# A change to a kernel

A Trainium2 kernel in raw Bass. Each change is traced through the code before it is run; then its result is given, and at the end why.

## The inputs

From the reference program:

~~~python
D_MODEL = 1024
BATCH = 1
SEQ = 256
DEPTH = 2
N_A = DEPTH // 2
N_B = DEPTH - N_A
N_DENSE = (DEPTH + 1) // 2
N_MOE = DEPTH // 2
HEAD_DIM = 128
N_HEADS_A = D_MODEL // HEAD_DIM
N_KV_HEADS_A = 2
GROUP_A = N_HEADS_A // N_KV_HEADS_A
N_IDX_HEADS = 8
IDX_DIM = 64
MAX_TOPK = 256
N_HEADS_B = D_MODEL // HEAD_DIM
ROPE_THETA = 500000.0
ROT_FRAC = 4
Q_BLOCK = 128
NORM_EPS = 1e-6
D_FF = 2816
N_EXPERTS = 8
TOP_K_EXPERTS = 2
A_Q = N_HEADS_A * HEAD_DIM
A_K = N_KV_HEADS_A * HEAD_DIM
A_V = N_KV_HEADS_A * HEAD_DIM
A_QI = N_IDX_HEADS * IDX_DIM
A_KI = IDX_DIM
A_WI = N_IDX_HEADS
A_IN = A_Q + A_K + A_V + A_QI + A_KI + A_WI
A_SPLITS = (A_Q, A_Q + A_K, A_Q + A_K + A_V, A_Q + A_K + A_V + A_QI, A_Q + A_K + A_V + A_QI + A_KI)
KV_B = 2 * N_HEADS_B * HEAD_DIM
kernel_name = "yoco_dsa_stickbreaking_moe_block"
_drawn_inputs = setup_inputs
def setup_inputs(seed: int = 0) -> dict:
    key = jax.random.key(seed)
    ks = iter(jax.random.split(key, 32))
    def w(shape, fan_in):
        return jax.random.normal(next(ks), shape, jnp.float32) * (fan_in ** -0.5)
    def gain(shape):
        return 1.0 + 0.02 * jax.random.normal(next(ks), shape, jnp.float32)
    return {
        "x": jax.random.normal(next(ks), (BATCH, SEQ, D_MODEL), jnp.float32),
        "a_norm_w": gain((N_A, D_MODEL)),
        "a_w_in": w((N_A, D_MODEL, A_IN), D_MODEL),
        "a_q_norm_w": gain((N_A, HEAD_DIM)),
        "a_k_norm_w": gain((N_A, HEAD_DIM)),
        "a_w_out": w((N_A, A_Q, D_MODEL), A_Q),
        "kv_norm_w": gain((D_MODEL,)),
        "kv_w": w((D_MODEL, KV_B), D_MODEL),
        "b_norm_w": gain((N_B, D_MODEL)),
        "b_w_q": w((N_B, D_MODEL, N_HEADS_B * HEAD_DIM), D_MODEL),
        "b_w_out": w((N_B, N_HEADS_B * HEAD_DIM, D_MODEL), N_HEADS_B * HEAD_DIM),
        "ffn_norm_w": gain((DEPTH, D_MODEL)),
        "dense_w_gate_up": w((N_DENSE, D_MODEL, 2 * D_FF), D_MODEL),
        "dense_w_down": w((N_DENSE, D_FF, D_MODEL), D_FF),
        "moe_router_w": w((N_MOE, D_MODEL, N_EXPERTS), D_MODEL),
        "moe_w_gate_up": w((N_MOE, N_EXPERTS, D_MODEL, 2 * D_FF), D_MODEL),
        "moe_w_down": w((N_MOE, N_EXPERTS, D_FF, D_MODEL), D_FF),
    }
def setup_inputs(seed=0):
    import zlib
    import numpy as np
    out = dict(_drawn_inputs(seed))
    spreads = {}
    factors = {'a_q_norm_w': 3.475, 'a_k_norm_w': 3.697, 'kv_norm_w': 2.736, 'b_norm_w': 3.362}
    for name, (base, spread) in spreads.items():
        noise = np.random.default_rng([zlib.crc32(name.encode()), seed]).standard_normal(out[name].shape)
        drawn = base * np.exp(spread * noise) if base else spread * noise
        out[name] = __import__('jax').numpy.asarray(drawn.astype(out[name].dtype))
    for name, factor in factors.items():
        out[name] = (out[name] * factor).astype(out[name].dtype)
    return out
~~~

## The kernel

This version passes the check below. Parts that the changes do not touch are left out, as marked.

~~~python
import concourse.bass as bass
from concourse import mybir
from concourse.alu_op_type import AluOpType as ALU
from contextlib import ExitStack
P = 128
TOK = 256
NT = TOK // P
DM = 1024
KD = DM // P
HD = 128
NH = 8
NKV = 2
# ... lines 13 to 19 left out
STEPS = F // FSTEP
NEXP = 8
SLOTS = 96
CHUNKS = -(-TOK // SLOTS)
JOBS = NEXP * CHUNKS
RING = 4
# ... lines 26 to 43 left out
def program(nc, x, a_norm_w, a_w_in, a_q_norm_w, a_k_norm_w, a_w_out, kv_norm_w, kv_w, b_norm_w,
# ... lines 45 to 50 left out
    with ctx:
        def sb(name, shape, dt=f32):
            return ctx.enter_context(nc.sbuf_tensor(name, shape, dt))
        def sem(name):
            return ctx.enter_context(nc.semaphore(name))
        up_ring = sb("up_ring", [P, RING, 4096])
        dn_ring = sb("dn_ring", [P, RING, 2048])
        up_hi = sb("up_hi", [P, 2, 2048], f32r)
        up_lo = sb("up_lo", [P, 2, 2048], f32r)
        with nc.sbuf_tensor("uT_in", [P, KD, TOK], f32) as uT_in:
# ... lines 61 to 66 left out
        uT_hi = sb("uT_hi", [P, KD, TOK], f32r)
        uT_lo = sb("uT_lo", [P, KD, TOK], f32r)
        q_T = sb("q_T", [P, NH, TOK])
# ... lines 70 to 72 left out
        kT_a = sb("kT_a", [P, NKV, TOK])
# ... lines 74 to 89 left out
        rows_f = sb("rows_f", [P, 8, NT, NEXP])
# ... lines 91 to 93 left out
        u_rows = nc.dram_tensor("u_rows", (TOK, DM), f32, kind="Internal").ap()
        y_rows = nc.dram_tensor("y_rows", (JOBS * SLOTS, DM), f32, kind="Internal").ap()
        ident, before, upto = cst[:, K_ID:K_ID + P], cst[:, K_BEFORE:K_BEFORE + P], cst[:, K_UPTO:K_UPTO + P]
# ... lines 97 to 112 left out
        def take(n):
            at[0] += n
            assert at[0] <= RING * 2048
# ... lines 116 to 135 left out
        sp = [two_heads(v) for v in (work[:, 0:768], work[:, 768:1536], work[:, 1536:2304], take(768))]
# ... lines 137 to 149 left out
        m_pickT = work[0:SLOTS, 1792:1792 + TOK]
        q_flat = q_T[:, :, :].rearrange("p h t -> p (h t)")
        h_T = q_T
        route_T = work[0:NEXP, 0:TOK]
        m_y = q_flat[0:SLOTS, 0:DM]
# ... lines 155 to 159 left out
        y_second = up_ring[:, (T_MOE + 7) % RING, 0:NT * DM].rearrange("p (t c) -> p t c", t=NT)
        pair = [ctx.enter_context(nc.psum_tensor(f"pair{i}", [P, 1024], f32)) for i in range(4)]
# ... lines 162 to 165 left out
        bank = [pair[i // 2][:, 512 * (i % 2):512 * (i % 2) + 512] for i in range(8)]
# ... lines 167 to 172 left out
        up_in = [sem(f"up_in{s}") for s in range(RING)]
        dn_in = [sem(f"dn_in{s}") for s in range(RING)]
        up_h, up_l, up_used = sem("up_h"), sem("up_l"), sem("up_used")
        dn_h, dn_l, dn_used = sem("dn_h"), sem("dn_l"), sem("dn_used")
# ... lines 177 to 193 left out
        silu_done, hid_raw, hid_h, hid_l = sem("silu_done"), sem("hid_raw"), sem("hid_h"), sem("hid_l")
        bk_sb, bq_sb = sem("bk_sb"), sem("bq_sb")
        z_ps, z_abs, z_exp, z_log = sem("z_ps"), sem("z_abs"), sem("z_exp"), sem("z_log")
        sp_done, kept_ps, stick_done, stick_consts = sem("sp_done"), sem("kept_ps"), sem("stick_done"), sem("stick_consts")
        v_ps, v_sb = sem("v_ps"), sem("v_sb")
        hT_ps, hT_act, hT_dve = sem("hT_ps"), sem("hT_act"), sem("hT_dve")
        routeT_ps, routeT_act, routeT_dve, total_ps = sem("routeT_ps"), sem("routeT_act"), sem("routeT_dve"), sem("total_ps")
        route_ps, route_top, route_exp, sel_done = sem("route_ps"), sem("route_top"), sem("route_exp"), sem("sel_done")
        rank_ps, jobs_known = sem("rank_ps"), sem("jobs_known")
        first_gather, first_u_act, first_u_dve = sem("first_gather"), sem("first_u_act"), sem("first_u_dve")
        e_silu, e_raw, e_hT, e_hT_h = sem("e_silu"), sem("e_raw"), sem("e_hT"), sem("e_hT_h")
# ... lines 205 to 210 stand in the diff
        y_in_first = [sem(f"y_in_first{t}") for t in range(NT)]
        y_in_second = [sem(f"y_in_second{t}") for t in range(NT)]
        row_step = sem("row_step")
        u_ready, u_out, m_x_in, e_token_ps, e_token = (sem(n) for n in ("u_ready", "u_out", "m_x_in", "e_token_ps", "e_token"))
        block = ctx.enter_context(nc.Block())
        def up_tile(n, cols=512):
            return up_ring[:, n % RING, 0:KD * cols].rearrange("p (k c) -> p k c", k=KD)
        def index_tile(half):
            return up_ring[:, half, 0:4 * I_COLS].rearrange("p (k c) -> p k c", k=4)
        def ffn_up(s):
            return up_ring[:, s, :].rearrange("p (k g c) -> p k g c", k=KD, g=2)
        def ffn_dn(s):
            return dn_ring[:, s, :].rearrange("p (b n) -> p b n", b=2)
# ... lines 224 to 230 left out
        def up_arrived(n):
            return 16 * sum(2 if T_DENSE <= m < T_DENSE + STEPS or m in (T_IN + 2, T_IN + 4) else 1 for m in range(n % RING, n + 1, RING))
        def dn_arrived(n):
            return 16 * (n // RING + 1)
        def job_arrived(first, i, k, before_jobs, transfers):
            slot = [(first + j) % RING for j in range(STEPS)]
            return k * (16 * transfers * slot.count(slot[i])) + (before_jobs + 16 * transfers * slot[:i + 1].count(slot[i]))
        def job_up_arrived(i, k):
            last = max(n for n in range(T_MOE) if n % RING == (T_MOE + i) % RING)
            return job_arrived(T_MOE, i, k, up_arrived(last), 2)
        def job_dn_arrived(i, k):
            last = max(n for n in range(STEPS) if n % RING == (STEPS + i) % RING)
            return job_arrived(STEPS, i, k, dn_arrived(last), 1)
        def job_free(first, i, k):
            last_user = i - RING if i >= RING else max(range(i, STEPS, RING)) - STEPS
# ... lines 246 to 248 left out
        THIRD = SLOTS // 3
# ... lines 250 to 261 left out
        def job_piece(first, i, p, k):
            return k * (2 * STEPS) + (2 * (first + i) + p)
        def buffer(ring, n, cols):
            return ring[:, n % 2, 0:cols]
        def raw_piece(n, cols=512):
            tile, part = tile_part(n)
            return up_ring[:, tile % RING, 4 * cols * part:4 * cols * (part + 1)]
        def softmax_part(g):
            i0, n, t, ps = ((0, 4, 0, bank[4]), (0, 4, 1, pair[1]), (4, 2, 0, bank[5]), (4, 2, 1, bank[6]),
# ... lines 271 to 274 left out
        def _(sp):
            for t in range(NT):
                sp.dma_start(h[:, t, :], x[0, P * t:P * t + P, :]).then_inc(x_in[t], 16)
            def columns(n, w, *blocks):
                if n >= RING:
                    sp.wait_ge(*((up_used, 2 * (n - RING + 1)) if n - RING < T_OUT else (up_l, split_end(n - RING))))
                src = w.rearrange("(k p) c -> p k c", p=P)
                cols, at = sum(size for _, size in blocks), 0
                for c0, size in blocks:
                    sp.dma_start(up_tile(n, cols)[:, :, at:at + size], src[:, :, c0:c0 + size]).then_inc(up_in[n % RING], 16)
                    at += size
            for half, k0, k1, arrived in ((0, 0, 2, idx_first), (0, 2, 4, up_in[0]), (1, 0, 4, up_in[1])):
                rows = slice(512 * half + P * k0, 512 * half + P * k1)
                sp.dma_start(index_tile(half)[:, k0:k1, :],
                             a_w_in[0, rows, C_QI:C_QI + I_COLS].rearrange("(k p) c -> p k c", p=P)).then_inc(arrived, 16)
            sp.dma_start(cst[:, P:K_END], consts[:, P:K_END]).then_inc(consts_in, 16)
            for j in IN_TILES:
                columns(T_IN + j, a_w_in[0], *IN_TILES[j])
                if j == 2:
                    sp.dma_start(qk_w[:, 0, :], a_q_norm_w[0].partition_broadcast(P)).then_inc(qkw_in, 16)
                    sp.dma_start(qk_w[:, 1, :], a_k_norm_w[0].partition_broadcast(P)).then_inc(qkw_in, 16)
                    sp.dma_start(router[:, :, :], moe_router_w[0].rearrange("(k p) e -> p k e", p=P)).then_inc(router_in, 16)
# ... lines 297 to 300 left out
            for i in range(STEPS + DN_LATE):
                if i < STEPS:
                    n = T_DENSE + i
                    sp.wait_ge(*((up_used, 2 * (n - RING + 1)) if n - RING < T_OUT else (up_l, split_end(n - RING))))
                    for g in range(2):
                        sp.dma_start(ffn_up(n % RING)[:, :, g, :], dup[:, :, g, FSTEP * i:FSTEP * (i + 1)])\
                          .then_inc(up_in[n % RING], 16)
                m = i - DN_LATE
                if m == 0:
                    sp.wait_ge(o_ps, 2)
                if m >= RING:
                    sp.wait_ge(dn_l, 2 * (m - RING + 1))
                if m >= 0:
                    sp.dma_start(ffn_dn(m % RING), ddn[:, 2 * m:2 * m + 2, :]).then_inc(dn_in[m % RING], 16)
# ... lines 315 to 319 left out
            def expert_up(i, e):
                s = (T_MOE + i) % RING
                if i < STEPS - 1:
                    c = 512 * (i // 2)
                    for part in range(2):
                        src = eup[bass.ds(e, 1), :, 4 * part:4 * part + 4, i % 2, c:c + 512]
                        sp.dma_start(up_tile(T_MOE + i)[:, 4 * part:4 * part + 4, :], src.rearrange("e p k c -> (e p) k c"))\
                          .then_inc(up_in[s], 16)
                else:
                    for g in range(2):
                        src = eup[bass.ds(e, 1), :, :, g, FSTEP * i:FSTEP * (i + 1)]
                        sp.dma_start(ffn_up(s)[:, :, g, :], src.rearrange("e p k c -> (e p) k c")).then_inc(up_in[s], 16)
            def expert_dn(i, e):
                s = (STEPS + i) % RING
                src = edn[bass.ds(e, 1), :, 2 * i:2 * i + 2, :]
                sp.dma_start(ffn_dn(s), src.rearrange("e p b n -> (e p) b n")).then_inc(dn_in[s], 16)
            for i in range(RING):
                sp.wait_ge(up_l, split_end(T_MOE + i - RING))
                expert_up(i, 0)
                m = i - DN_LATE
                if m == 0:
                    sp.wait_ge(o_ps, 4)
                if m >= 0:
                    sp.wait_ge(dn_l, 2 * (STEPS + m - RING + 1))
                    expert_dn(m, 0)
            def job(k, e, next_e, last=False):
                for i in range(RING, STEPS + RING):
                    if i < STEPS or not last:
                        sp.wait_ge(up_used, job_free(T_MOE, i % STEPS, k + i // STEPS))
                        expert_up(i % STEPS, e if i < STEPS else next_e)
                    m = i - DN_LATE
                    if m < STEPS or not last:
                        sp.wait_ge(dn_used, job_free(STEPS, m % STEPS, k + m // STEPS))
                        expert_dn(m % STEPS, e if m < STEPS else next_e)
            with sp.Fori(0, NEXP - 1) as k:
                job(k, k, k + 1)
            sp.wait_ge(jobs_known, 1)
            last_job = sp.value_load(n_last_job[0:1, 0:1], min_val=NEXP - 1, max_val=JOBS - 1)
            with sp.If(last_job > NEXP - 1):
                for c in range(1, CHUNKS):
                    job(c * NEXP - 1, NEXP - 1, 0)
# ... lines 361 to 370 stand in the diff
        def _(pe):
            def uT_half(n, half):
                for b in (2 * half, 2 * half + 1):
                    for t in range(NT):
                        if b % 2 == 0:
                            pe.wait_ge(h_done, 4 * (n - 1) + NT * half + t + 1)
                        for k in (2 * b, 2 * b + 1):
                            c = 256 * (k % 2) + P * t
                            mm = pe.transpose(bank[uT_bank[n][b]][:, c:c + P], h[:, t, P * k:P * k + P], ident)
                    mm.then_inc(uT_ps, 1)
            def widened(n):
                pe.wait_ge(diag_done, n)
# ... lines 383 to 430 left out
            def project(j, t, ks=range(KD)):
                cols = sum(size for _, size in IN_TILES[j])
                if ks[0] == 0:
                    if t == 0:
                        pe.wait_ge(up_in[j % RING], up_arrived(j))
# ... lines 436 to 450 left out
            def index_scores(t, heads, first_bank):
                keys = P * (t + 1)
                for n, i in enumerate(heads):
                    part = slice(ID * (i % 2), ID * (i % 2) + ID)
# ... lines 455 to 484 left out
            def weighted_values(heads, p):
                for i in heads:
                    ps, v = pair[p][:, TOK * (i % 4):TOK * (i % 4) + TOK], slice(HD * (i // GROUP), HD * (i // GROUP) + HD)
                    pe.matmul(ps, v_raw[:, 0, v], probT[:, i, 0:TOK], start=True, stop=False)
                    mm = pe.matmul(ps[:, P:TOK], v_raw[:, 1, v], probT[:, i, TOK:TOK + P], start=False, stop=True)
# ... lines 490 to 564 left out
            def columns_tokens(n, p0, c0s, second_half=None):
                hi, lo = (buffer(b, n, 2048).rearrange("p (k c) -> p k c", k=4) for b in (up_hi, up_lo))
                for b, c0 in enumerate(c0s):
                    if b == 2 and second_half is not None:
                        second_half()
                    for j in range(4):
                        k = 4 * (n % 2) + j
                        mm = product(pair[p0][:, TOK * b:TOK * b + TOK], hi[:, j, c0:c0 + P], lo[:, j, c0:c0 + P],
# ... lines 573 to 585 left out
            def dense_dn(i):
                d_hi, d_lo = d_parts(i)
                for f in range(2):
# ... lines 589 to 593 left out
                    for t, half in ((0, 0), (1, 0), (0, 1), (1, 1)):
                            c = slice(512 * half, 512 * half + 512)
# ... lines 596 to 599 left out
                    mm.then_inc(dn_used, 1)
# ... lines 601 to 619 left out
            def sticks_z(j):
                if j == 3:
                    pe.wait_ge(stick_done, 1)
                for i in (2 * j, 2 * j + 1):
                    ps = bank[2 * (j % 3) + i % 2]
                    pe.matmul(ps[:, 0:TOK], kT_b[:, i, 0:P], q_T[:, i, :], start=True, stop=False, skip_group_check=True)
                    pe.matmul(ps[:, TOK:TOK + P], kT_b[:, i, P:TOK], q_T[:, i, P:TOK], start=False, stop=False, skip_group_check=True)
                    diagonal = ps[:, 0:2 * TOK].rearrange("p (b c) -> p b c", b=2)[:, :, 0:P]
# ... lines 628 to 630 left out
            def sticks_kept(j):
                pe.wait_ge(sp_done, j + 1)
                for i in range(2):
                    ps, src = bank[2 * (j % 3) + i], sp[j][:, i, :]
                    pe.matmul(ps[:, 0:TOK], upto, src[:, 0:TOK], start=False, stop=False, skip_group_check=True)
                    pe.matmul(ps[:, P:TOK], minus_ones, src[:, TOK:TOK + P], start=False, stop=False, skip_group_check=True)
                    mm = pe.matmul(ps[:, TOK:TOK + P], upto, src[:, TOK:TOK + P], start=False, stop=True, skip_group_check=True)
                mm.then_inc(kept_ps, 1)
            def weighted_heads(half, p):
                for i in range(4 * half, 4 * half + 4):
                    if i % 2 == 0:
                        pe.wait_ge(stick_done, i // 2 + 1)
                    ps = pair[p][:, TOK * (i % 4):TOK * (i % 4) + TOK]
                    pe.matmul(ps, v_b[:, 0, HD * i:HD * i + HD], att[:, i, 0:TOK], start=True, stop=False)
                    mm = pe.matmul(ps[:, P:TOK], v_b[:, 1, HD * i:HD * i + HD], att[:, i, TOK:TOK + P], start=False, stop=True)
# ... lines 646 to 762 left out
            def on_third(out, a, w, place, start, stop):
                return pe.matmul(out, a, w, start=start, stop=stop, tile_position=(0, THIRD * place), skip_group_check=True)
            def part_of(v, place):
                return v[THIRD * place:THIRD * place + THIRD, :]
            def expert_up(k, i, p):
                s = (T_MOE + i % STEPS) % RING
# ... lines 769 to 778 left out
                for j in range(4 * p, 4 * p + 4):
                    start, stop = j == 0, j == KD - 1
                    thirds = [m_u_now[:, SLOTS * j + THIRD * n:SLOTS * j + THIRD * n + THIRD] for n in range(3)]
                    if whole_tile(i):
                        w = up_tile(T_MOE + i % STEPS)[:, j, :]
                        for n in range(3):
                            on_third(part_of(ps, n)[:, 0:384], thirds[n], w[:, 0:384], n, start, stop)
                        for n in range(3):
                            mm = on_third(part_of(ps, 3)[:, P * n:P * n + P], thirds[n], w[:, 384:512], 3, start and n == 0, stop)
                    else:
                        w = ffn_up(s)[:, j, :, :]
                        for n in range(3):
                            on_third(part_of(ps, n)[:, 0:384].rearrange("p (g c) -> p g c", g=2), thirds[n], w[:, :, 0:192],
                                     n, start, stop)
                        for n in range(3):
                            out = part_of(ps, 3)[:, 0:384].rearrange("p (g c) -> p g c", g=2)[:, :, 64 * n:64 * n + 64]
                            mm = on_third(out, thirds[n], w[:, :, 192:256], 3, start and n == 0, stop)
# ... lines 796 to 799 left out
                    pe.wait_ge(e_hT_h, k * GROUPS + g)
                for f in range(3):
                    mm = pe.transpose(bank[6][:, P * f:P * f + P], m_hid[:, g % GROUPS % 2, P * f:P * f + P], ident)
                mm.then_inc(e_hT, 1)
            def hidden_third(i, f, n):
                block = 2 * (i % STEPS % 2) + f
                if block < 3:
                    return m_hT[:, block, THIRD * n:THIRD * n + THIRD]
                return m_hT[:, n, SLOTS:SLOTS + THIRD]
            def expert_dn(k, i):
                pe.wait_ge(dn_in[(STEPS + i % STEPS) % RING], job_dn_arrived(i % STEPS, k + i // STEPS))
                pe.wait_ge(e_hT_h, k * GROUPS + (GROUPS * (i // STEPS) + i % STEPS // 2 + 1))
# ... lines 812 to 829 stand in the diff
                    expert_up(k, i, 0)
                if g is not None and (g < GROUPS or not last):
                    hidden_T(k, g)
                if up:
                    expert_up(k, i, 1)
                if i == 6 and last:
                    pe.wait_ge(e_pick, k + 1)
                    pe.wait_ge(e_u, k + 1)
                    for t in range(NT):
                        mm = pe.transpose(bank[5][0:SLOTS, P * t:P * t + P], m_pick[:, t, :], ident)
                    mm.then_inc(e_pickT, 1)
                if i == 8 and not last:
                    gather(k + 1)
                if i == 5 and not last:
                    pe.wait_ge(e_u, k + 1)
                    slot_tokens(k + 1)
                if i >= DN_LATE and (i - DN_LATE < STEPS or not last):
                    expert_dn(k, i - DN_LATE)
            def job(k, last=False):
                for i in range(FIRST, STEPS + FIRST):
# ... lines 850 to 862 stand in the diff
            for k in range(NEXP - 1):
                job(k)
            pe.wait_ge(jobs_known, 1)
            last_job = pe.value_load(n_last_job[0:1, 0:1], min_val=NEXP - 1, max_val=JOBS - 1)
            with pe.If(last_job < NEXP):
                job(NEXP - 1, last=True)
                scatter_last(NEXP - 1)
            with pe.Else():
                with pe.Fori(NEXP - 1, JOBS - 1) as k:
                    job(k)
                job(last_job, last=True)
                scatter_last(last_job)
        @block.scalar
        def _(act):
# ... lines 877 to 880 left out
            def copy(out_, in_, scale=1.0):
                return act.activation(out_, in_, ACT.Copy, scale=scale)
            def up_piece(n, unsplit=0):
                tile, part = tile_part(n)
                if part == 0:
                    act.wait_ge(up_in[tile % RING], up_arrived(tile))
                if n >= 2 * T_IN + 6:
                    act.wait_ge(up_used, n - 3 if n in (2 * T_OUT, 2 * T_OUT + 1) else n - 1)
                copy(buffer(up_hi, n, 2048), raw_piece(n)).then_inc(up_h, 1 + unsplit)
            def dn_piece(n):
                if n % 2 == 0:
                    act.wait_ge(dn_in[(n // 2) % RING], dn_arrived(n // 2))
                if n >= 2:
                    act.wait_ge(dn_used, n - 1)
                copy(buffer(dn_hi, n, DM), ffn_dn((n // 2) % RING)[:, n % 2, :]).then_inc(dn_h, 1)
            def squares_half(n, half):
                for t in range(NT):
# ... lines 898 to 901 left out
                    c = slice(512 * half, 512 * half + 512)
# ... lines 903 to 913 left out
            def uT_half(n, half, norm):
                for b in (2 * half, 2 * half + 1):
                    act.wait_ge(uT_ps, 4 * n + b + 1)
                    for k in (2 * b, 2 * b + 1):
                        c = 256 * (k % 2)
                        e = copy(uT_hi[:, k, :], bank[uT_bank[n][b]][:, c:c + TOK], nw[:, KD * norm + k:KD * norm + k + 1])
                    e.then_inc(uT_h, 1)
            def output_part(n, ps):
                act.wait_ge(o_ps, n + 1)
                copy(uT_hi[:, 4 * (n % 2):4 * (n % 2) + 4, :], pair[ps][:, :].rearrange("p (i t) -> p i t", i=4)).then_inc(o_h, 1)
# ... lines 924 to 926 left out
            for b in (0, 2):
                act.wait_ge(uT_ps, b + 1)
                for k in (2 * b, 2 * b + 1):
                    c = 256 * (k % 2)
                    e = copy(uT_in[:, k, :], bank[uT_bank[0][b]][:, c:c + TOK], nw[:, KD * NORM_A + k:KD * NORM_A + k + 1])
# ... lines 932 to 935 left out
            def proj_copy(j, t):
                act.wait_ge(*((proj_ps, j - 1) if j < 4 and t == 0 else (up_used, 2 * j + t + 1)))
                cols = sum(size for _, size in IN_TILES[j])
                copy(in_rows[j][:, t, :], bank[(NT * j + t) % 4][:, 0:cols], rs[:, 0, t:t + 1]).then_inc(proj_sb, 1)
# ... lines 940 to 963 left out
            def heads_T(n, ps):
                act.wait_ge(qk_T, n + 1)
                dst = kT_a[:, :, :] if n == 0 else q_T[:, 2 * (n - 1):2 * n, :]
                copy(dst, ps.rearrange("p (i t) -> p i t", i=2)).then_inc(qk_T_sb, 1)
# ... lines 968 to 977 left out
            def weights_T(g):
                i0, n, _, ps, _ = softmax_part(g)
                act.wait_ge(probT_ps, g + 1)
                copy(probT[:, i0:i0 + n, P:], ps.rearrange("p (i s) -> p i s", i=n)).then_inc(probT_act, 1)
            act.wait_ge(uT_act, 2)
            act.wait_ge(uT_dve, 2)
            for half in range(2):
                c = slice(4 * half, 4 * half + 4)
                copy(uT_hi[:, c, :], uT_in[:, c, :]).then_inc(in_h, 1)
            up_piece(4)
            up_piece(5)
            for t in range(NT):
                act.wait_ge(up_used, 3 + t)
                act.wait_ge(rs_done, t + 1)
                for g in range(2):
                    copy(index_rows[:, t, I_HALF * g:I_HALF * g + I_HALF], bank[2 * t + g][:, 0:I_HALF], rs[:, 0, t:t + 1])\
                        .then_inc(proj_sb, 1)
            act.wait_ge(idx_T, 1)
            for n in range(2):
                copy(qiT[:, 2 * n:2 * n + 2, :], bank[4 + n].rearrange("p (j t) -> p j t", j=2)).then_inc(idx_T_sb, 1)
            copy(kiT, bank[6][:, 0:TOK]).then_inc(idx_T_sb, 1)
# ... lines 999 to 1047 left out
            for i in range(STEPS):
# ... lines 1049 to 1055 left out
                if 1 <= i < STEPS - 1:
                    act.wait_ge(dn_used, 2 * i)
                d_hi, d_lo = d_parts(i)
                copy(d_hi, d_raw[:, i % 2]).then_inc(hid_h, 1)
# ... lines 1060 to 1078 left out
            def abs_exp(j):
                act.wait_ge(z_ps, j + 1)
                act.activation(sp[j], both_banks(pair[j % 3]), ACT.Abs).then_inc(z_abs, 1)
                act.wait_ge(z_abs, j + 1)
                act.activation(sp[j], sp[j], ACT.Exp, scale=-1.0).then_inc(z_exp, 1)
            def log1p(j):
                act.wait_ge(z_exp, j + 1)
                act.activation(sp[j], sp[j], ACT.Ln, bias=1.0).then_inc(z_log, 1)
            def stick_weights(j):
                act.wait_ge(kept_ps, j + 1)
                act.activation(att[:, 2 * j:2 * j + 2, :], both_banks(pair[j % 3]), ACT.Exp).then_inc(stick_done, 1)
            def values_copy(half):
                for t in range(NT):
# ... lines 1092 to 1095 left out
                    copy(v_b[:, t, 512 * half:512 * half + 512], bank[6 + t], rs[:, 2, t:t + 1]).then_inc(v_sb, 1)
# ... lines 1097 to 1116 left out
            def stream_T(half):
                act.wait_ge(hT_ps, 2 * half + 1)
                copy(h_T[:, 4 * half:4 * half + 4, 0:P], bank[4 + 2 * half].rearrange("p (j c) -> p j c", j=4)).then_inc(hT_act, 1)
# ... lines 1120 to 1124 left out
            copy(route_T[:, 0:P], bank[0][0:NEXP, 0:P]).then_inc(routeT_act, 1)
            squares_half(3, 1)
            roots(3)
            for b, known in ((0, first_u_act), (2, e_u_now)):
                act.wait_ge(first_gather, b + 1)
                for k in (2 * b, 2 * b + 1):
                    c = slice(SLOTS * k, SLOTS * k + SLOTS)
                    e = copy(m_u_now[:, c], bank[gather_bank[b]][:, SLOTS * (k % 2):SLOTS * (k % 2) + SLOTS],
# ... lines 1133 to 1138 left out
            def gathered(k):
                act.wait_ge(e_u, k + 1)
                act.wait_ge(up_used, job_piece(T_MOE, 0, 0, k))
                copy(m_u_now, m_u).then_inc(e_u_now, 1)
            def silu_step(k, g):
                tile = STEPS * (g // GROUPS) + 2 * (g % GROUPS)
                act.wait_ge(up_used, job_piece(T_MOE, tile, 2, k))
                gate, v = bank[tile_bank[2 * (g % GROUPS) % 3]], m_hid[:, g % GROUPS % 2, :]
                if whole_group(g):
                    act.activation(v, gate[:, 0:384], ACT.Silu).then_inc(e_silu, 1)
                else:
                    act.activation(v[0:SLOTS, 0:192], gate[0:SLOTS, 0:192], ACT.Silu)
                    act.activation(v[SLOTS:P, :].rearrange("p (n c) -> p n c", n=3)[:, :, 64:128],
                                   gate[SLOTS:P, 0:192].rearrange("p (n c) -> p n c", n=3), ACT.Silu).then_inc(e_silu, 1)
            def hidden_step(k, g):
                act.wait_ge(e_hT, k * GROUPS + (g + 1))
                src = bank[6][:, 0:384].rearrange("p (f c) -> p f c", f=3)
                if whole_group(g):
                    copy(m_hT, src).then_inc(e_hT_h, 1)
                else:
                    copy(m_hT[:, 0, 0:SLOTS], src[:, 0, 0:SLOTS])
# ... lines 1160 to 1168 stand in the diff
                if i == STEPS and not last:
                    gathered(k + 1)
                if i == STEPS + 2:
                    result(k)
                g = silu_group(i)
                if g is not None and (g < GROUPS or not last):
                    silu_step(k, g)
                g = hidden_group(i)
                if g is not None and (g < GROUPS or not last):
                    hidden_step(k, g)
                if i == 7 and last:
                    act.wait_ge(e_pickT, 1)
                    copy(m_pickT, bank[5][0:SLOTS, 0:TOK]).then_inc(e_pickT_sb, 1)
# ... lines 1182 to 1196 left out
        def _(pool):
# ... lines 1198 to 1205 left out
            pool.memset(m_y, 0.0).then_inc(y_zero, 1)
            pool.wait_ge(y_zero, 1)
            pool.dma_start(y_rows[(NEXP - 1) * SLOTS:, :].rearrange("(j s) c -> s j c", s=SLOTS),
                           m_y.unsqueeze(1).to_broadcast([SLOTS, JOBS - NEXP + 1, DM])).then_inc(y_cleared, 16)
            pool.wait_ge(dn_used, 2 * STEPS)
# ... lines 1211 to 1218 left out
            def folded(v):
                for n in (4, 2, 1):
                    then_next(pool.tensor_tensor(v[:, :, 0:n], v[:, :, 0:n], v[:, :, n:2 * n], ALU.add))
# ... lines 1222 to 1231 left out
            row, second, first_row, second_row, gate1, gate2, kept, spare = (rows_f[:, j] for j in range(8))
            then_next(pool.tensor_tensor(row, rank, expert_row, ALU.add))
            for c in range(1, CHUNKS):
                then_next(pool.tensor_scalar(spare, rank, SLOTS * c - NO_SLOT, float((NEXP - 1) * SLOTS), ALU.is_ge, ALU.mult))
                then_next(pool.tensor_tensor(row, row, spare, ALU.add))
# ... lines 1237 to 1244 left out
            then_next(pool.tensor_scalar(spare[:, 0, 0:1], misc[:, 0, 6:7], float(SLOTS), float((NEXP - 1) * SLOTS) - NO_SLOT,
                                         ALU.mult, ALU.add))
# ... lines 1247 to 1250 left out
            then_next(pool.tensor_tensor(second_row, second_row, first_row, ALU.add))
            then_next(pool.tensor_scalar(rows_i[:, 0, :].unsqueeze(2), first_row, NO_SLOT, None, ALU.add))
            then_next(pool.tensor_scalar(rows_i[:, 1, :].unsqueeze(2), second_row, NO_SLOT, None, ALU.add))
            def save(k):
# ... lines 1255 to 1259 left out
                pool.wait_ge(e_y_act, k + 2)
                pool.wait_ge(e_y_dve, k + 2)
                pool.dma_start(y_rows[bass.ds(k * SLOTS, SLOTS), :], m_y).then_inc(y_out, 16)
# ... lines 1263 to 1277 left out
            pool.wait_ge(up_used, job_piece(T_MOE, 7, 2, last_job))
# ... lines 1279 to 1284 left out
        def _(dve):
            marks = [0]
            def mark(ins):
                marks[0] += 1
                ins.then_inc(dve_chain, 1)
                return marks[0]
            def reads(n):
                dve.wait_ge(dve_chain, n)
            def rstd(n, t):
                dve.wait_ge(sumsq, 4 * n + NT + t + 1)
                dve.scalar_tensor_tensor(rs[:, n, t:t + 1], mean_sq[:, n, t, 0:1], EPS, mean_sq[:, n, t, 1:2], ALU.add, ALU.add)\
# ... lines 1296 to 1298 left out
            def diagonal(n):
                for t in range(NT):
                    reads(mark(rstd(n, t)))
                    last = dve.tensor_scalar(rs_diag[:, P * t:P * t + P], ident, rs[:, n, t:t + 1], None, ALU.mult)
                last.then_inc(diag_done, 1)
            def widen(n):
                dve.wait_ge(wide_ps, n)
                if n == 2:
                    dve.tensor_scalar(rs_wide[:, 0, :], bank[7][:, 0:TOK], SCALE, None, ALU.mult)
                dve.tensor_copy(rs_wide[:, n - 1, :], bank[(6, 7)[n - 1]][:, 0:TOK]).then_inc(wide_done, 1)
# ... lines 1309 to 1312 left out
            def dn_piece(n):
                dve.wait_ge(dn_h, n + 1)
                dve.tensor_tensor(buffer(dn_lo, n, DM), ffn_dn((n // 2) % RING)[:, n % 2, :],
                                  buffer(dn_hi, n, DM).bitcast(f32), ALU.subtract).then_inc(dn_l, 1)
            def uT_half(m, n, half, norm):
                for b in (2 * half, 2 * half + 1):
                    dve.wait_ge(uT_h, 4 * (m - 1) + b + 1)
                    for k in (2 * b, 2 * b + 1):
                        c = 256 * (k % 2)
                        last = dve.scalar_tensor_tensor(uT_lo[:, k, :], bank[uT_bank[n][b]][:, c:c + TOK],
# ... lines 1323 to 1325 left out
            def output_part(n, ps):
                dve.wait_ge(o_h, n + 1)
                c = slice(4 * (n % 2), 4 * (n % 2) + 4)
                dve.tensor_tensor(uT_lo[:, c, :], pair[ps][:, :].rearrange("p (i t) -> p i t", i=4),
                                  uT_hi[:, c, :].bitcast(f32), ALU.subtract).then_inc(o_l, 1)
            def add_half(tile0, first_bank, res0, half):
                for t in range(NT):
# ... lines 1333 to 1336 left out
                    c = slice(512 * half, 512 * half + 512)
                    dve.tensor_tensor(h[:, t, c], h[:, t, c], bank[first_bank + 2 * half + t], ALU.add).then_inc(h_done, 1)
            def rope(v, half, tables):
# ... lines 1340 to 1348 left out
                reads(mark(dve.tensor_tensor(t4, x1, s1, ALU.mult)))
                dve.tensor_tensor(x1, t1, t2, ALU.subtract)
                return dve.tensor_tensor(x2, t3, t4, ALU.add)
# ... lines 1352 to 1361 left out
            for b in (1, 3):
                dve.wait_ge(uT_ps, b + 1)
                for k in (2 * b, 2 * b + 1):
                    c = 256 * (k % 2)
                    last = dve.tensor_scalar(uT_in[:, k, :], bank[uT_bank[0][b]][:, c:c + TOK],
# ... lines 1367 to 1370 left out
            for half in range(2):
                c = slice(4 * half, 4 * half + 4)
# ... lines 1373 to 1378 left out
            reads(mark(rope_heads(index_rows[:, :, 0:C_WI - C_QI], ID, index_tables)))
# ... lines 1380 to 1387 left out
            def add_score(t, i):
                if i:
                    reads(done[t])
                done[t] = mark(dve.scalar_tensor_tensor(score[t], rel[t][:, i, :], w_idx[:, t, i:i + 1],
                                                        masks[t] if i == 0 else score[t], ALU.mult, ALU.add))
            def take_eight():
                for t in range(NT):
                    reads(done[t])
                    done[t] = mark(dve.max(top8[:, t, :], score[t]))
                for t in range(NT):
                    reads(done[t])
                    done[t] = mark(dve.match_replace(score[t], top8[:, t, :], score[t], TAKEN))
# ... lines 1400 to 1422 left out
            reads(mark(last))
            reads(mark(rope_heads(k_raw, HD, key_tables)))
# ... lines 1425 to 1432 left out
            for t in range(NT):
                reads(done[t])
                done[t] = mark(dve.tensor_scalar(bias[t], score[t], 0.5 * (TAKEN + NOT_CAUSAL), MASKED, ALU.is_ge, ALU.mult))
            for t in range(NT):
                reads(done[t])
# ... lines 1438 to 1446 left out
            def row_maxima(g):
# ... lines 1448 to 1451 left out
                reads(mark(dve.tensor_reduce(soft[:, 0, r:r + n], ps.rearrange("p (i s) -> p i s", i=n), AX.X, ALU.max, negate=True)))
                dve.tensor_tensor(soft[:, 0, r:r + n], soft[:, 0, r:r + n], qk_rs[:, t, i0:i0 + n], ALU.mult).then_inc(rowmax_done, 1)
            def normalise(g):
# ... lines 1455 to 1457 left out
                reads(mark(dve.reciprocal(soft[:, 2, r:r + n], soft[:, 1, r:r + n])))
# ... lines 1459 to 1493 left out
            for i in range(STEPS):
# ... lines 1495 to 1500 left out
                gate, up = (pair[i % 2][:, :].rearrange("p (f c) -> p f c", f=2)[:, :, TOK * g:TOK * g + TOK] for g in range(2))
# ... lines 1502 to 1504 left out
                dve.tensor_tensor(d_silu[:, i % 2], gate, rs_wide[:, 0:1, :].to_broadcast([P, 2, TOK]), ALU.mult)\
# ... lines 1506 to 1516 left out
            for half in range(2):
                for t in range(NT):
                    c = slice(512 * half, 512 * half + 512)
                    if (t, half) != (1, 1):
                        dve.wait_ge(down_done, NT * half + t + 1)
                    else:
                        dve.wait_ge(dn_used, 2 * STEPS)
                    dve.scalar_tensor_tensor(h[:, t, c], bank[4 + 2 * t + half], rs[:, 1, t:t + 1], h[:, t, c],
                                             ALU.mult, ALU.add).then_inc(h_done, 1)
# ... lines 1526 to 1531 left out
            def scaled_heads(dst, ps, factor=1):
                return dve.tensor_tensor(dst, ps[:, :].rearrange("p (i t) -> p i t", i=4),
                                         rs_wide[:, factor:factor + 1, :].to_broadcast([P, 4, TOK]), ALU.mult)
# ... lines 1535 to 1537 left out
            scaled_heads(q_T[:, 0:4, :], pair[bq_pair[0]]).then_inc(bq_sb, 1)
# ... lines 1539 to 1543 left out
            scaled_heads(q_T[:, 4:8, :], pair[bq_pair[1]]).then_inc(bq_sb, 1)
# ... lines 1545 to 1547 left out
            scaled_heads(kT_b[:, 0:4, :], pair[bk_pair[0]], 0).then_inc(bk_sb, 1)
# ... lines 1549 to 1551 left out
            scaled_heads(kT_b[:, 4:8, :], pair[bk_pair[1]], 0).then_inc(bk_sb, 1)
# ... lines 1553 to 1555 left out
            def softplus(j):
                dve.wait_ge(z_log, j + 1)
                dve.scalar_tensor_tensor(sp[j], both_banks(pair[j % 3]), 0.0, sp[j], ALU.max, ALU.add).then_inc(sp_done, 1)
# ... lines 1559 to 1571 left out
            def stream_T(half):
                dve.wait_ge(hT_ps, 2 * half + 2)
                dve.tensor_copy(h_T[:, 4 * half:4 * half + 4, P:TOK], bank[5 + 2 * half].rearrange("p (j c) -> p j c", j=4))\
                   .then_inc(hT_dve, 1)
            dve.memset(slot_of[:, :, JOBS:JOBS + 1], NO_SLOT).then_inc(e_y_act, 1)
            dve.memset(gate_of[:, :, 0:1], 0.0).then_inc(e_y_dve, 1)
# ... lines 1578 to 1584 left out
            dve.tensor_copy(route_T[:, P:TOK], bank[2][0:NEXP, 0:P]).then_inc(routeT_dve, 1)
            dve.wait_ge(route_ps, 1)
            reads(mark(dve.tensor_copy(lg, bank[1][:, 0:NT * NEXP].rearrange("p (t e) -> p t e", t=NT))))
            for t in range(NT):
                last = dve.max(top8[:, t, :], lg[:, t, :])
            reads(mark(last))
# ... lines 1591 to 1593 left out
            reads(mark(dve.tensor_tensor(eq, lg, second.to_broadcast(wide), ALU.is_equal)))
            for t in range(NT):
                dve.tensor_tensor_scan(rank[:, t, :], ones[:, 0:NEXP], eq[:, t, :], 0.0, ALU.mult, ALU.add)
            reads(mark(dve.tensor_scalar(misc[:, :, 1:2], misc[:, :, 0:1], -1.0, 2.0, ALU.mult, ALU.add)))
            reads(mark(dve.tensor_tensor(fits, rank, misc[:, :, 1:2].to_broadcast(wide), ALU.is_le)))
            reads(mark(dve.tensor_tensor(fits, fits, eq, ALU.mult)))
            dve.tensor_tensor(routed, fits, gt, ALU.add).then_inc(sel_done, 1)
            for t in range(NT):
                last = rstd(3, t)
            reads(mark(last))
# ... lines 1604 to 1606 left out
            reads(mark(dve.tensor_scalar(rank, ranks, -NO_SLOT, None, ALU.add)))
            reads(mark(dve.tensor_tensor(rank, rank, routed, ALU.mult)))
# ... lines 1609 to 1615 left out
            slots = [dve.tensor_scalar(slot_of[:, :, NEXP * c:NEXP * (c + 1)], rank, NO_SLOT - SLOTS * c, None, ALU.add)
                     for c in range(CHUNKS)]
            reads(mark(slots[-1]))
# ... lines 1619 to 1622 left out
            def first_slots(b):
                dve.wait_ge(*((first_gather, b + 1) if b < 3 else (e_gather, 1)))
                for k in (2 * b, 2 * b + 1):
                    c = slice(SLOTS * k, SLOTS * k + SLOTS)
# ... lines 1627 to 1630 left out
            dve.wait_ge(total_ps, 1)
            dve.tensor_reduce(misc[:, 0, 5:6], bank[1][:, 2 * NEXP:3 * NEXP], AX.X, ALU.max)
            for t in range(NT):
                last = dve.tensor_scalar(misc[:, t, 2:3], first[:, t, :], rs[:, 3, t:t + 1], -1.0, ALU.mult, ALU.mult)
            last.then_inc(route_top, 1)
            first_slots(3)
            def gathered(k):
                dve.wait_ge(e_gather, k + 1)
                dve.wait_ge(e_u_now, k)
                w = nw[:, KD * NORM_F1:KD * (NORM_F1 + 1)].rearrange("p (b j) -> p b j", b=2).unsqueeze(3)\
                    .to_broadcast([P, 2, 4, SLOTS])
                src = pair[2][:, :].rearrange("p (b c) -> p b c", b=2)[:, :, 0:4 * SLOTS].rearrange("p b (j c) -> p b j c", j=4)
                dve.tensor_tensor(m_u.rearrange("p (b j c) -> p b j c", b=2, j=4), src, w, ALU.mult).then_inc(e_u, 1)
# ... lines 1644 to 1653 stand in the diff
                tile = STEPS * (g // GROUPS) + 2 * (g % GROUPS)
                dve.wait_ge(e_silu, k * GROUPS + (g + 1))
                v = m_hid[:, g % GROUPS % 2, :]
                if whole_group(g):
                    dve.wait_ge(up_used, job_piece(T_MOE, tile + 1, 2, k))
                    dve.tensor_tensor(v, v, bank[tile_bank[(tile + 1) % STEPS % 3]][:, 0:384], ALU.mult).then_inc(e_raw, 1)
                else:
                    up = bank[tile_bank[tile % STEPS % 3]]
                    dve.tensor_tensor(v[0:SLOTS, 0:192], v[0:SLOTS, 0:192], up[0:SLOTS, 192:384], ALU.mult)
                    rest = v[SLOTS:P, :].rearrange("p (n c) -> p n c", n=3)[:, :, 64:128]
                    dve.tensor_tensor(rest, rest, up[SLOTS:P, 192:384].rearrange("p (n c) -> p n c", n=3), ALU.mult).then_inc(e_raw, 1)
            def result(k):
                dve.wait_ge(dn_used, job_piece(STEPS, STEPS, 0, k))
                dve.wait_ge(y_saved, k + 1)
                dve.tensor_copy(m_y[:, 512:768], bank[3][0:SLOTS, 0:256])
                dve.tensor_copy(m_y[64:96, 768:1024], bank[3][96:128, 0:256]).then_inc(e_y_dve, 1)
# ... lines 1670 to 1691 left out
            def late_routing():
# ... lines 1693 to 1695 left out
                reads(mark(dve.tensor_scalar(misc[:, 0, 6:7], misc[:, 0, 5:6], float(SLOTS), float(JOBS - NEXP),
                                             ALU.is_gt, ALU.mult)))
                for t in range(NT):
                    dve.tensor_tensor_scan(rows_f[:, 1, t, :], ones[:, 0:NEXP], routed[:, t, :], 0.0, ALU.mult, ALU.add)
                dve.tensor_scalar(n_last_job[:, :], misc[:, 0, 6:7], float(NEXP - 1), None, ALU.add).then_inc(e_u, 1)
                dve.wait_ge(route_exp, 1)
                reads(mark(dve.tensor_tensor(ex, ex, routed, ALU.mult)))
                reads(mark(dve.tensor_reduce(misc[:, :, 3:4], ex, AX.X, ALU.add)))
                reads(mark(dve.reciprocal(misc[:, :, 4:5], misc[:, :, 3:4])))
                reads(mark(dve.tensor_tensor(gate, ex, misc[:, :, 4:5].to_broadcast(wide), ALU.mult)))
# ... lines 1706 to 1719 left out
            add_scattered(last_job, 0)
            add_scattered(last_job, 1)
def shape_constants():
# ... lines 1723 to 1736 left out
    angle = np.arange(TOK, dtype=np.float32)[:, None] * inv.astype(np.float32)[None, :]
# ... lines 1738 to 1743 left out
def kernel(**inputs):
# ... lines 1745 to 1752 left out
    args.append(nc.dram_tensor("out_0", (1, TOK, DM), mybir.dt.float32, kind="ExternalOutput").ap())
    program(nc, *args)
    return run_bass_kernel_spmd(nc, [arrays], core_ids=[0]).results[0]["out_0"]
~~~

## The check

Each version is built for the chip and then run in the instruction-level simulator with its race detector on. The run must end, and the outputs must be finite and agree with the reference within bounds. A version can fail by a data race, a semaphore race, a deadlock, NaN or inf, wrong values, a read of memory that it has not written, or a refusal by the build. The simulator fills memory that was never written with NaN and refuses most reads of bytes that still belong to an earlier tile.

## Change 1, to the kernel above

~~~diff
--- before.py
+++ after.py
@@ -205,6 +205,7 @@
         e_y_act, e_y_dve = sem("e_y_act"), sem("e_y_dve")
         e_pick, e_pickT, e_pickT_sb = sem("e_pick"), sem("e_pickT"), sem("e_pickT_sb")
         e_gather, e_u, e_u_now = sem("e_gather"), sem("e_u"), sem("e_u_now")
+        e_y_left = sem("e_y_left")
         e_scatter, e_added, out_done = sem("e_scatter"), sem("e_added"), sem("out_done")
         y_out, y_saved, tick_done, tick_last = sem("y_out"), sem("y_saved"), sem("tick_done"), sem("tick_last")
         y_zero, y_cleared = sem("y_zero"), sem("y_cleared")
@@ -361,10 +362,10 @@
                     with sp.Fori(0, NEXP - 1) as e:
                         job(e + c * NEXP, e, e + 1)
             job(last_job, NEXP - 1, None, last=True)
-            for t in range(NT):
-                for half in range(2):
+            for half in range(2):
+                for t in range(NT):
                     c = slice(512 * half, 512 * half + 512)
-                    sp.wait_ge(e_added, 2 * t + half + 1)
+                    sp.wait_ge(e_added, NT * half + t + 1)
                     sp.dma_start(out[0, P * t:P * t + P, c], h[:, t, c]).then_inc(out_done, 16)
             sp.wait_ge(out_done, 16 * 2 * NT)
         @block.tensor
@@ -812,18 +813,30 @@
                 if i % STEPS == 0:
                     pe.wait_ge(e_y_act, k + (i // STEPS + 1))
                     pe.wait_ge(e_y_dve, k + (i // STEPS + 1))
-                y = pair[1]
-                for f in range(2):
-                    w = ffn_dn((STEPS + i % STEPS) % RING)[:, f, :]
+                w = ffn_dn((STEPS + i % STEPS) % RING)
+                thirds = [[hidden_third(i, f, n) for n in range(3)] for f in range(2)]
+                def left(f):
                     start, stop = i % STEPS == 0 and f == 0, i % STEPS == STEPS - 1 and f == 1
-                    thirds = [hidden_third(i, f, n) for n in range(3)]
                     for n in range(3):
-                        on_third(part_of(y, n)[:, 0:512], thirds[n], w[:, 0:512], n, start, stop)
+                        on_third(part_of(bank[2], n), thirds[f][n], w[:, f, 0:512], n, start, stop)
                     for n in range(2):
-                        on_third(part_of(y, 3)[:, 256 * n:256 * n + 256], thirds[n], w[:, 768:1024], 3, start and n == 0, stop)
+                        mm = on_third(part_of(bank[2], 3)[:, 256 * n:256 * n + 256], thirds[f][n], w[:, f, 768:1024], 3,
+                                      start and n == 0, stop)
+                    return mm
+                def right(f):
+                    start, stop = i % STEPS == 0 and f == 0, i % STEPS == STEPS - 1 and f == 1
                     for n in range(3):
-                        on_third(part_of(y, n)[:, 512:768], thirds[n], w[:, 512:768], n, start, stop)
-                    on_third(part_of(y, 3)[:, 512:768], thirds[2], w[:, 768:1024], 3, start, stop).then_inc(dn_used, 1)
+                        on_third(part_of(bank[3], n)[:, 0:256], thirds[f][n], w[:, f, 512:768], n, start, stop)
+                    return on_third(part_of(bank[3], 3)[:, 0:256], thirds[f][2], w[:, f, 768:1024], 3, start, stop)
+                if i % STEPS < STEPS - 1:
+                    for f in range(2):
+                        left(f)
+                        right(f).then_inc(dn_used, 1)
+                else:
+                    left(0)
+                    left(1).then_inc(dn_used, 1)
+                    right(0)
+                    right(1).then_inc(dn_used, 1)
             def iteration(k, i, last=False):
                 up, g = i < STEPS or not last, hidden_group(i)
                 if up:
@@ -850,13 +863,15 @@
                     iteration(k, i, last)
             def scatter_last(k):
                 pe.wait_ge(e_pickT_sb, 1)
-                for half in range(2):
-                    pe.wait_ge((e_y_act, e_y_dve)[half], k + 2)
-                    c = slice(512 * half, 512 * half + 512)
-                    pe.matmul(pair[2][:, c], m_pickT[:, 0:P], m_y[:, c], start=True, stop=True).then_inc(e_scatter, 1)
-                for half in range(2):
-                    c = slice(512 * half, 512 * half + 512)
-                    pe.matmul(pair[0][:, c], m_pickT[:, P:TOK], m_y[:, c], start=True, stop=True).then_inc(e_scatter, 1)
+                pe.wait_ge(e_y_left, k + 1)
+                for t in range(NT):
+                    pe.matmul((pair[2], pair[0])[t][:, 0:512], m_pickT[:, P * t:P * t + P], m_y[:, 0:512], start=True, stop=True)\
+                      .then_inc(e_scatter, 1)
+                pe.wait_ge(e_y_act, k + 2)
+                pe.wait_ge(e_y_dve, k + 2)
+                for t in range(NT):
+                    pe.matmul((pair[2], pair[0])[t][:, 512:1024], m_pickT[:, P * t:P * t + P], m_y[:, 512:1024], start=True, stop=True)\
+                      .then_inc(e_scatter, 1)
             gather_first()
             for i in range(FIRST):
                 iteration(0, i)
@@ -1160,9 +1175,9 @@
                     copy(m_hT[0:64, 1, 0:SLOTS], src[0:64, 1, 0:SLOTS])
                     copy(m_hT[64:128, 1, 0:SLOTS].rearrange("p (n c) -> p n c", n=3), src[64:128, :, SLOTS:P]).then_inc(e_hT_h, 1)
             def result(k):
-                act.wait_ge(dn_used, job_piece(STEPS, STEPS, 0, k))
+                act.wait_ge(dn_used, job_piece(STEPS, STEPS - 1, 1, k))
                 act.wait_ge(y_saved, k + 1)
-                copy(m_y[:, 0:512], bank[2][0:SLOTS, :])
+                copy(m_y[:, 0:512], bank[2][0:SLOTS, :]).then_inc(e_y_left, 1)
                 copy(m_y[0:32, 768:1024], bank[2][96:128, 0:256])
                 copy(m_y[32:64, 768:1024], bank[2][96:128, 256:512]).then_inc(e_y_act, 1)
             def iteration(k, i, last=False):
@@ -1644,10 +1659,10 @@
             def add_saved(rows_in, rows, which, t):
                 dve.wait_ge(rows_in[t], 16)
                 dve.scalar_tensor_tensor(h[:, t, :], rows[:, t, :], rows_f[:, which, t, 0:1], h[:, t, :], ALU.mult, ALU.add)
-            def add_scattered(k, t):
-                for half in range(2):
+            def add_scattered(k, half):
+                for t in range(NT):
                     c = slice(512 * half, 512 * half + 512)
-                    dve.wait_ge(e_scatter, 2 * t + half + 1)
+                    dve.wait_ge(e_scatter, NT * half + t + 1)
                     dve.scalar_tensor_tensor(h[:, t, c], (pair[2], pair[0])[t][:, c], gate_of[:, t, bass.ds(k + 1, 1)], h[:, t, c],
                                              ALU.mult, ALU.add).then_inc(e_added, 1)
             def multiply_step(k, g):
~~~

### Trace

**Step 1. The hunks, in order.**
- Semaphores: `e_y_left` is added.
- SP: the output DMAs loop half outer and t inner, and wait on `e_added` at `NT * half + t + 1`.
- PE `expert_dn`: the products go to `bank[2]` (`left`) and `bank[3]` (`right`). The last tile runs left(0), left(1), inc, right(0), right(1), inc on `dn_used`.
- PE `scatter_last`: left halves for both t come after `e_y_left`, right halves after `e_y_act` and `e_y_dve`. It writes `pair[2]` and `pair[0]` and increments `e_scatter`.
- ACT `result`: the `dn_used` threshold changes, and the first copy increments `e_y_left`.
- DVE `add_scattered`: the parameter is now `half`, t is the inner loop, and the `e_scatter` waits are renumbered.

**Step 2. `e_y_left`: values.** Its only incrementer is ACT's `copy(m_y[:, 0:512], ...)`, once per `result`. It starts at 0, so result(0) makes 1 and result(k) makes k+1. PE waits for `k + 1`. By contrast `e_y_act` gets one extra increment from `dve.memset(slot_of...)`, hence `k + 2` there. With k = 7 the waits are 8 and 9. In the Else branch k is the register `last_job`, and the expression has the same form as the existing `k + 2` wait. One incrementer, one waiter: the counts agree.

**Step 3. Does `expert_dn` compute the same sums?** `ffn_dn` yields [P, 2, 1024], so `w[:, f, 0:512]` is the old `w[:, 0:512]`. `bank[2]` is `pair[1][:, 0:512]` and `bank[3]` is `pair[1][:, 512:1024]`, so `bank[3][..., 0:256]` is the old 512:768.

Start flags, tile 0, f = 0: quadrants 0 to 2 of bank 2 each get one starting matmul. Quadrant 3 starts with n = 0 on columns 0:256, then n = 1 without start on columns 256:512, whose bits were just cleared, so it overwrites. Bank 3 starts each quadrant once. By the Trainium skill's PSUM page, a start clears one bank times the written quadrants, so bank 3's start cannot touch bank 2's sums.

Middle tile 5: no start or stop, order left(0), right(0), inc, left(1), right(1), inc, as before. Last tile (STEPS - 1): start is false throughout, so regrouping only changes which bank is visited when. Each bank still gets f = 0, then f = 1. The values are unchanged.

**Step 4. Does the first increment of the last tile mislead anyone?** Each tile still gives two increments, so totals stay at 2 * STEPS per job. At the last tile the first increment no longer says that the f = 0 weights are spent, since right(0) reads them later. A ring refill needs both blocks of the tile, and `expert_dn` on SP loads both with one DMA after `job_free`. The body of `job_free` is partly left out (lines 246 to 248). A slot holding both f blocks had to be fully read before the change as well, which takes the second increment, and that one still follows right(1).

What of `m_hT`? ACT overwrites it in `hidden_step` after `e_hT`, which PE increments on a later transpose. The Trainium skill's tensor-engine page says matmuls start and complete in program order, so every dn matmul issued before that transpose has finished. This suspicion fades.

**Step 5. Is ACT's early threshold exact?** `job_piece(STEPS, STEPS - 1, 1, k)` = k·2·STEPS + 2(2·STEPS - 1) + 1, one less than the old 4·STEPS + k·2·STEPS. For k = 0 with STEPS symbolic: 4·STEPS - 1. That value is reached by left(1) of the job's last tile. In-order completion makes all earlier left matmuls complete too. ACT then reads only bank 2 while PE writes only bank 3: different banks, no collision. DVE's `result` still waits for the full count before reading bank 3.

Can PE write bank 2 again too soon? The next job's first dn tile waits on `e_y_act` and `e_y_dve`, and `e_y_act` is on ACT's last read of bank 2. The door is shut there.

**Step 6. Scatter, early half.** The operands are `m_pickT` (after `e_pickT_sb`) and `m_y[:, 0:512]` (after `e_y_left`). Meanwhile ACT writes `m_y[0:32, 768:1024]` and `m_y[32:64, 768:1024]`, and DVE writes columns 512:1024. None overlaps columns 0:512.

Outputs: t = 0 gives bank 4, t = 1 gives bank 0. ACT and DVE may still be reading banks 2 and 3, so no bank is shared. Is bank 0 still being read by an expert multiply? PE has already run the last `hidden_T`, whose input `m_hid` comes from `multiply_step`; the head of `hidden_T`, with its wait, is partly left out. The last dn tile itself waits on `e_hT_h`, which follows that transpose, so PE reaches the scatter after those reads. Bank 4's gather was read by DVE before `e_u`, which PE awaited in `iteration`.

Late half: bank 5 held the pick transpose, read by ACT before `e_pickT_sb`; bank 1 is like bank 0. `m_y[:, 512:1024]` is written by both engines, and both are awaited. Every byte has a writer.

**Step 7. Renumbered counts.** `e_scatter`: (t0,h0) = 1, (t1,h0) = 2, (t0,h1) = 3, (t1,h1) = 4. DVE waits 2·half + t + 1: 1, 2, 3, 4 for the same pairs, reading `(pair[2], pair[0])[t][:, c]`. `e_added` increments in that order and SP waits 1 to 4 with the same nesting. The callers `add_scattered(last_job, 0)` and `(last_job, 1)` are adjacent, so they now mean halves and cover all four blocks. DVE reads bank 4 while PE may write bank 0, and bank 0 while PE may write bank 5.

**Step 8. DVE read after write on `h`.** `add_saved` writes all of `h[:, t, :]`, and its calls lie in lines 1670 to 1691, left out. Both final calls come after them. If the last one is t = 1, the read of `h[:, 1, 0:512]` formerly had two instructions between; now it has one, the t = 0 add. The Trainium skill's vector page says one intervening DVE op removes the stale read. If the last is t = 0, the first add is the same instruction as before. A residual doubt remains about the detector's rule, since no semaphore is printed there.

**Step 9. Can it hang?** ACT's wait is lower than before. PE waits for `e_y_left` only after its last dn product, which is what ACT needs. SP follows DVE's order, and DVE follows PE's. No cycle appears.

**Step 10. Weighing.** No fault was found. The riskiest new access is ACT reading bank 2 while PE still accumulates. It is closed by `left(1).then_inc(dn_used, 1)` together with `right` writing only `bank[3]`. The shortened distance on `h` in DVE is the remaining uncertainty, a possible race. The forecast is a pass.

Verdict before the run: it passes the check (chance of passing: 88 in 100).

### Result

The version failed with a data race.

~~~text
RaceCondition: Single-core race (core 0)
READ(h) without proper synchronization with prior op WRITE(h) which is DVE instruction #448, but this READ is only synchronized with DVE instructions through #447.
Prior Instruction I-13655 : DVE TensorScalarPtr wait:S[y_in_second1]>=16 out=[dt.float32@h_set+1024:[[2048, 128], [1, 1024]]] in=[dt.float32@up_ring_set+5120:[[16384, 128], [1, 1024]], dt.float32@rows_f_set+88:[[128, 128], [1, 1]], dt.float32@h_set+1024:[[2048, 128], [1, 1024]]] op0=AluOpType.mult reverse0=False op1=AluOpType.add reverse1=False apply_transpose=False is_tensor_scalar_addr=False is_scalar_tensor_tensor=True is_tensor_tensor_scan=False negate_second_output=False 
Current Instruction I-13671 : DVE TensorScalarPtr out=[dt.float32@h_set+1024:[[2048, 128], [1, 512]]] in=[dt.float32@pair0_set:[[1024, 128], [1, 512]], dt.float32@gate_of_set:R[DVE_tmp_13676][[50, 128], [1, 1]], dt.float32@h_set+1024:[[2048, 128], [1, 512]]] op0=AluOpType.mult reverse0=False op1=AluOpType.add reverse1=False apply_transpose=False is_tensor_scalar_addr=False is_scalar_tensor_tensor=True is_tensor_tensor_scan=False negate_second_output=False  update:S[e_added]++1
~~~

## Trying a fix

Step 8 names this pair: #448 is `add_saved` writing `h[:, 1, :]`, and I-13671 reads `h[:, 1, 0:512]`, covered only through #447. The renumbered `e_scatter` wait 2 no longer follows `e_y_dve`. A repair must order every saved addition before the scattered ones; a counted semaphore does.

~~~diff
--- before.py
+++ after.py
@@ -206,5 +206,5 @@
         e_pick, e_pickT, e_pickT_sb = sem("e_pick"), sem("e_pickT"), sem("e_pickT_sb")
         e_gather, e_u, e_u_now = sem("e_gather"), sem("e_u"), sem("e_u_now")
-        e_y_left = sem("e_y_left")
+        e_y_left, e_rows_added = sem("e_y_left"), sem("e_rows_added")
         e_scatter, e_added, out_done = sem("e_scatter"), sem("e_added"), sem("out_done")
         y_out, y_saved, tick_done, tick_last = sem("y_out"), sem("y_saved"), sem("tick_done"), sem("tick_last")
@@ -1659,6 +1659,8 @@
             def add_saved(rows_in, rows, which, t):
                 dve.wait_ge(rows_in[t], 16)
-                dve.scalar_tensor_tensor(h[:, t, :], rows[:, t, :], rows_f[:, which, t, 0:1], h[:, t, :], ALU.mult, ALU.add)
+                dve.scalar_tensor_tensor(h[:, t, :], rows[:, t, :], rows_f[:, which, t, 0:1], h[:, t, :], ALU.mult, ALU.add)\
+                   .then_inc(e_rows_added, 1)
             def add_scattered(k, half):
+                dve.wait_ge(e_rows_added, 2 * NT)
                 for t in range(NT):
                     c = slice(512 * half, 512 * half + 512)
~~~

Each saved addition now increments `e_rows_added` on completion, and both `add_scattered` calls wait for 4, so #448 precedes I-13671. The early scatter stays. The count assumes one executed call for each of `y_in_first` and `y_in_second` per t; those calls are left out. Fewer would deadlock, more could leave one uncovered. Four is likely, since two row sets and two token blocks exist. A further race behind this one is a smaller risk. Chance of passing: 88 in 100.

The patched version passed the check.

The patched version passed; it was not run on a chip. The patch cures the fault: the write now signals completion and the read waits for it. The count of four guessed at left-out calls; the pass excludes fewer than four. "A repair must order every saved addition" asks more than the message, which names one pair. The cost is that the t=0 add also waits for t=1's saved write. The early left-half scatter stays.

## Why change 1 failed

The rule is the race detector's, and the message states it: a DVE read of bytes that an earlier DVE instruction wrote must be synchronized with that write, and program order does not supply this. `add_saved` carried no increment, so only an increment on a later DVE instruction or an explicit drain could cover its write.

Before the change, the t=1, half 0 add waited for `e_scatter` 3, whose matmul followed PE's wait on `e_y_dve` at `k + 2`. That route through PE, with DVE's own `result` issued after `add_saved`, is the likely protection; where DVE calls the two is not printed. Count 2 now stands behind `e_y_left`, an ACT increment.

The vector page that step 8 cites measured, for the cases it lists, that one intervening DVE op removes a stale same-engine read; the detector does not count that as an ordering. Nothing printed says what a chip would read for these shapes.

The trace in hindsight. Step 8 went wrong. It found the right pair and then let one intervening DVE op stand in for an ordering. Its count, "now it has one, the t = 0 add", takes in only the adds that are printed; if `result` is issued after `add_saved`, its two copies stand between as well. That sentence reports measurements on a chip; the detector's rule was left as "a residual doubt", though the check runs that detector.

The printed code showed the gap: `add_saved` ends without `then_inc`, while the DVE code elsewhere wraps dependent operations in `reads(mark(...))`. Step 7 recounted `e_scatter` as numbers only and did not ask which waits each count stands behind. Step 10 called ACT's read of bank 2 the riskiest access, when the `h` read was the unresolved one.

When a change moves a DVE read, or alters the waits before it, and an earlier DVE instruction wrote the same bytes, find a semaphore increment, on that write or on a later DVE instruction, or an explicit drain between the two, that orders the pair, and recheck what each changed wait used to imply; a measured intervening-op effect does not satisfy this detector.
